# A change to a kernel

A Trainium2 kernel in Tile. Each change is traced through the code before it is run; then its result is given, and at the end why.

## The inputs

From the reference program:

~~~python
D_MODEL = 2048
BATCH = 1
SEQ = 256
DEPTH = 2
GRID_W = 64
CTX_LEN = 256
HEAD_DIM = 128
N_Q_HEADS = 8
N_KV_HEADS = 2
Q_PER_KV = N_Q_HEADS // N_KV_HEADS
ATTN_W = N_Q_HEADS * HEAD_DIM
KV_W = N_KV_HEADS * HEAD_DIM
Q_BLOCK = 128
ATTN_SCALE = HEAD_DIM ** -0.5
ROPE_THETA = 10000.0
AXIS_DIM = HEAD_DIM // 2
N_FREQ = AXIS_DIM // 2
CONV_CH = 1024
CONV_WIDTH = 31
CHUNK = 128
SGU_W = D_MODEL
SGU_GROUPS = 8
SGU_GW = SGU_W // SGU_GROUPS
EV_SPLITS = [KV_W, 2 * KV_W, 2 * KV_W + ATTN_W, 2 * KV_W + 2 * ATTN_W,
             2 * KV_W + 2 * ATTN_W + 2 * CONV_CH]
EV_IN = 2 * KV_W + 2 * ATTN_W + 3 * CONV_CH
EV_MIX = ATTN_W + CONV_CH
OD_IN = 3 * SGU_W
N_EVEN = (DEPTH + 1) // 2
N_ODD = DEPTH // 2
EPS = 1e-6
kernel_name = "hybrid_gqa_conformer_sgu_prefix_block"
_first_inputs = setup_inputs
_narrow_inputs = setup_inputs
~~~

The reference program's inputs, by name, type and shape:

~~~text
x: float32 [1, 256, 2048]
c: float32 [1, 2048]
ctx: float32 [1, 256, 2048]
c_ctx: float32 [2048]
ada_w: float32 [2, 2048, 6144]
ada_b: float32 [2, 6144]
norm_g: float32 [2, 2048]
ev_w_in: float32 [1, 2048, 5632]
ev_q_norm: float32 [1, 128]
ev_k_norm: float32 [1, 128]
ev_dw_w: float32 [1, 31, 1024]
ev_dw_b: float32 [1, 1024]
ev_ln_g: float32 [1, 1024]
ev_ln_b: float32 [1, 1024]
ev_w_out: float32 [1, 2048, 2048]
od_w_in: float32 [1, 2048, 6144]
od_ln_g: float32 [1, 2048]
od_ln_b: float32 [1, 2048]
od_ws: float32 [1, 8, 128, 128]
od_bs: float32 [1, 8, 128]
od_w_out: float32 [1, 2048, 2048]
final_g: float32 [2048]
~~~

## The kernel

This version passes the check below. Parts that the changes do not touch are left out, as marked.

~~~python
# ... lines 1 to 3 stand in the diff
import concourse.tile as tile
from concourse import mybir
from concourse.masks import make_identity
from concourse._compat import with_exitstack
F32 = mybir.dt.float32
F32R = mybir.dt.float32r
AF = mybir.ActivationFunctionType
ALU = mybir.AluOpType
AX = mybir.AxisListType
D = 2048
NKB = 16
T = 256
# ... lines 16 to 21 left out
SMALL = {}
_off = 0
for _n, _w in (
    ("ada_b", 96), ("norm_g", 32), ("dw_w", 8 * CW), ("dw_b", 8), ("ln_g", 8), ("ln_b", 8),
    ("od_ln_g", 16), ("od_ln_b", 16), ("final_g", 16), ("cos", 128), ("sin", 128),
):
# ... lines 28 to 43 stand in the diff
    tc: tile.TileContext,
    xT_d: bass.AP,
    cT_d: bass.AP,
    rows_d: bass.AP,
# ... lines 48 to 54 stand in the diff
    w_uz: bass.AP,
    w_out1: bass.AP,
    wsT_d: bass.AP,
    out_d: bass.AP,
):
# ... lines 60 to 70 stand in the diff
    nc.sync.dma_start(rows, rows_d)
    ccol = con.tile([128, NKB, 32], F32, name="ccol")
    nc.gpsimd.memset(ccol, 0.0)
# ... lines 74 to 79 stand in the diff
        o, tot = SMALL[n]
        return small[:, o + i : o + i + (tot if w is None else w)]
    ident = con.tile([128, 128], F32, name="ident")
    make_identity(nc, ident)
    onesD = con.tile([128, 32], F32, name="onesD")
    nc.vector.memset(onesD, 1.0 / D)
    onesC = con.tile([128, 32], F32, name="onesC")
# ... lines 87 to 89 left out
    epsc = con.tile([128, 1], F32, name="epsc")
    nc.vector.memset(epsc, EPS)
    rowh = con.tile([10, 128], F32R, name="rowh")
    rowl = con.tile([10, 128], F32R, name="rowl")
    nc.vector.tensor_copy(rowh, rows)
# ... lines 95 to 103 stand in the diff
        nc.vector.memset(q4[32 * g : 32 * g + 1, :], 1.0)
    def colsum(p, ones, src, n, tot):
        g = n % 4
        nc.tensor.matmul(p[32 * g : 32 * g + 32, :T], ones, src, start=n < 4, stop=n >= tot - 4, tile_position=(0, 32 * g))
    def colsum_all(p):
        r = tmp.tile([128, T], F32, tag="adar", name="csum", bufs=1)
        nc.scalar.copy(r, p[:, :T])
# ... lines 111 to 116 stand in the diff
    xh = [s8(f"xT{i}") for i in range(2)]
    def load_x():
        for i in range(2):
            nc.sync.dma_start(xh[i], xT_d[:, i * 8 : (i + 1) * 8, :])
    def xb(kb):
        return xh[kb // 8][:, kb % 8, :]
    modv = [con.tile([128, 3, NKB], F32, name=f"modv{i}") for i in range(2)]
    modc = con.tile([128, 2, NKB], F32, name="modc")
    class Job:
# ... lines 126 to 149 stand in the diff
            jb.load, jb.split, jb.mm = load, lambda: None, mm
# ... lines 151 to 181 stand in the diff
            eng.tensor_tensor(out=jb.lo.rearrange("p a b -> p (a b)"), in0=jb.raw, in1=hv.bitcast(F32),
# ... lines 183 to 209 stand in the diff
        for n, kp in enumerate(kps):
            def mmf(jb, kp=kp, n=n):
                if n == 0:
                    for i in range(len(hs)):
                        accs[i] = bank("acc")
                for i, (h, ch) in enumerate(hs):
                    for kt in range(2):
                        hh, hl = h(kp * 2 + kt)
                        sl = slice(ch * 128, ch * 128 + 128)
                        s0 = n == 0 and kt == 0
                        s1 = n == len(kps) - 1 and kt == 1
                        nc.tensor.matmul(accs[i], hh[:, sl], jb.hi[:, kt, :], start=s0, stop=False)
                        nc.tensor.matmul(accs[i], hh[:, sl], jb.lo[:, kt, :], start=False, stop=False)
                        nc.tensor.matmul(accs[i], hl[:, sl], jb.hi[:, kt, :], start=False, stop=s1)
                if n == len(kps) - 1:
                    for i in range(len(hs)):
                        post(i, accs[i])
            jobs.append(w_job(src_f(kp), 512, mmf))
    def hook(fn):
        jb = Job()
        jb.kind = "H"
        jb.load = jb.split = lambda: None
        jb.mm = fn
        return jb
    def rms_rB(src_half, name):
        pr = bank("rms")
        for i in range(2):
            sq = s8("sq")
            nc.scalar.activation(sq, src_half[i], AF.Square)
            for k in range(8):
                colsum(pr, onesD, sq[:, k, :], i * 8 + k, 16)
        pr = colsum_all(pr)
# ... lines 242 to 267 stand in the diff
        st["rx"] = rms_rB(xh, "rB0")
    def load_ctx():
        st["cx"] = [s8(f"cT{i}") for i in range(2)]
        for i in range(2):
            nc.sync.dma_start(st["cx"][i], cT_d[:, i * 8 : (i + 1) * 8, :])
# ... lines 273 to 291 stand in the diff
            out.append(x)
            want = (i + 1) * len(b) // len(a)
            out.extend(b[n:want])
# ... lines 295 to 338 stand in the diff
            cv[f"p{i // 2}"] = bank("conv")
        p = cv[f"p{i // 2}"]
        for n in range(t0, t1):
            t = TAPS[n]
            w = sm("dw_w", i * CW + t, 1)
# ... lines 344 to 346 left out
            if n == 0:
                nc.vector.tensor_scalar(out=o, in0=y, scalar1=w, scalar2=sm("dw_b", i, 1), op0=ALU.mult, op1=ALU.add)
            else:
                nc.vector.scalar_tensor_tensor(out=o, in0=y, scalar=w, in1=o, op0=ALU.mult, op1=ALU.add)
# ... lines 351 to 389 stand in the diff
            def post_a(a, i=i, da=da):
                part(da, a, g)
            def post_b(a, i=i, da=da, db=db):
                part(db, a, g)
                if last:
                    cv["g"] = gaT
                    nc.scalar.activation(db, db, AF.Sigmoid)
                    nc.vector.tensor_tensor(out=da, in0=da, in1=db, op=ALU.mult)
# ... lines 398 to 407 stand in the diff
    knb = con.tile([128, 128], F32, name="knb")
    pb = bank("knb_p")
    bcast(pb[:, :128], 1)
    nc.scalar.copy(knb, pb[:, :128])
    rtab = {}
    for nm, g in (("q", qnb), ("k", knb)):
        tt = con.tile([128, 2, 4, 64], F32, name=f"rt_{nm}")
        rtab[nm] = tt
        for c in range(2):
            co, si = sm("cos", c * 64, 64), sm("sin", c * 64, 64)
            for n, (gg, cs) in enumerate(((0, co), (1, si), (0, si), (1, co))):
                nc.vector.tensor_tensor(out=tt[:, c, n, :], in0=g[:, gg * 64 : gg * 64 + 64], in1=cs, op=ALU.mult)
    def rope(dst, src, nm, c, nh):
        def tb(n):
            return rtab[nm][:, c, n : n + 1, :].broadcast_to([128, nh, 64])
# ... lines 423 to 435 stand in the diff
            junk = tmp.tile([128, 128], F32, tag="sqj", name="sqj", bufs=1)
            nc.scalar.activation(junk, src[:, h * 128 : (h + 1) * 128], AF.Square, scale=HD ** -0.5,
                                 accum_out=ssq[:, h : h + 1])
        rsqrt(ssq, ssq)
        if mul is not None:
            nc.vector.tensor_scalar(out=ssq, in0=ssq, scalar1=mul, scalar2=None, op0=ALU.mult)
        return ssq
# ... lines 443 to 453 stand in the diff
            rope(kr, s3, "k", i, 2)
        else:
            nc.vector.tensor_tensor(out=kr, in0=s3, in1=knb.unsqueeze(1).broadcast_to([128, 2, 128]), op=ALU.mult)
        pt = bank("ktp")
        for h in range(2):
            nc.tensor.transpose(pt[:, h * 128 : (h + 1) * 128], kr[:, h, :], ident)
        nc.scalar.copy(at["kT"][:, :, i * 128 : (i + 1) * 128], pt[:, :256].rearrange("p (h k) -> p h k", h=2))
    def rope_q(i, cg):
        if "qT" not in at:
            at["qT"] = s8("qT", (NQ, T))
            at["rq"] = {}
        src = q_sb[:, i, cg * 512 : (cg + 1) * 512]
        at["rq"][i, cg] = head_rstd(src, 4, "qss", HD ** -0.5)
        qr = tmp.tile([128, 4, 128], F32, tag="P", name="qr", bufs=3)
        rope(qr, src.rearrange("p (h d) -> p h d", h=4), "q", i, 4)
        pt = bank("qtp")
        for h in range(4):
            nc.tensor.transpose(pt[:, h * 128 : (h + 1) * 128], qr[:, h, :], ident)
        nc.scalar.copy(at["qT"][:, cg * 4 : cg * 4 + 4, i * 128 : (i + 1) * 128],
                       pt.rearrange("p (h k) -> p h k", h=4))
    def attn_head(kvh, c, hq):
        h = kvh * 4 + hq
        S = bank("S")
# ... lines 477 to 482 left out
        nc.scalar.activation(P, S, AF.Exp, bias=mx[:, 1:2], scale=rq, accum_out=mx[:, 2:3])
# ... lines 484 to 486 left out
    def attn_tr(kvh, c, hq):
# ... lines 488 to 491 left out
        for kc in range(4):
            nc.tensor.transpose(pt[:, kc * 128 : (kc + 1) * 128], P[:, kc * 128 : (kc + 1) * 128], ident)
        nc.scalar.copy(at["PT"][:, :, hq, :], pt.rearrange("p (c q) -> p c q", c=4))
    def attn_pv(kvh, c):
        if "mix" not in at:
# ... lines 497 to 507 stand in the diff
        for p in range(2):
            s = slice(p * 4, p * 4 + 4)
            split_act(at["mix"][:, s, :], at["h"][0][:, s, :], at["h"][1][:, s, :])
    def attn_steps():
        out = []
        todo = [(kvh, c, hq) for kvh in range(NKV) for c in range(2) for hq in range(4)]
        for n in range(len(todo) + 2):
            if n < len(todo):
                out.append(lambda n=n: attn_head(*todo[n]))
            if n >= 2:
                out.append(lambda n=n: attn_tr(*todo[n - 2]))
                if n % 4 == 1:
                    out.append(("za", lambda n=n: attn_pv(*todo[n - 2][:2])))
        out.append(("za", attn_fin))
        return out
# ... lines 523 to 525 left out
    def out_part(w, l, h, fin, kbs, last):
        segs = []
        for cg in range(8):
            js = []
            def post(a, cg=cg):
                for b in range(2):
                    kb = 2 * cg + b
                    nc.vector.scalar_tensor_tensor(out=xb(kb), in0=a[:, b * T : (b + 1) * T],
                                                   scalar=modv[l][:, 2, kb : kb + 1], in1=xb(kb), op0=ALU.mult,
# ... lines 535 to 541 stand in the diff
    def rms_acc(key):
        def fin(cg):
            if cg == 0:
                l1[key] = bank("rms1")
# ... lines 546 to 551 stand in the diff
    def rstd_of(key, name):
        rB = tmp.tile([128, T], F32, tag="rB", name=name, bufs=2)
        rsqrt(rB, colsum_all(l1[key])[:, :T])
        return rB
    def prep1():
# ... lines 557 to 562 left out
    def h1(kb):
        a, b = l1["h"][kb // 8]
        return a[:, kb % 8, :], b[:, kb % 8, :]
    def v_part():
        js = []
        for cg in range(4):
            def post(i, a, cg=cg):
                if cg == 0:
                    l1[f"v{i}"] = s8(f"v{i}", (2048,))
                    l1[f"st{i}"] = con.tile([128, 4, 6], F32, name=f"bst{i}")
# ... lines 573 to 585 left out
    def sgu_const():
# ... lines 587 to 591 left out
        for j in range(2):
            pb = bank("bs_p")
# ... lines 594 to 601 left out
    def sgu_mixed(i):
        if i % 4 == 0:
            l1[f"m{i // 4}"] = s8(f"m{i // 4}")
        pm = bank("sgu")
# ... lines 606 to 619 left out
    def u_part():
        js = []
        for i in range(8):
            def post(a, i=i):
                ub = tmp.tile([128, 2, T], F32, tag="sg", name="ub", bufs=3)
                nc.scalar.activation(ub.rearrange("p a b -> p (a b)"), a, AF.Gelu_apprx_tanh)
# ... lines 626 to 632 stand in the diff
        for i in range(8):
            def post(a, i=i):
                if i % 4 == 0:
                    l1[f"mh{i // 4}"] = (s8("m1h", dt=F32R), s8("m1l", dt=F32R))
                zb = tmp.tile([128, 2, T], F32, tag="sg", name="zb", bufs=3)
                nc.scalar.activation(zb.rearrange("p a b -> p (a b)"), a, AF.Silu)
                s = slice((2 * i) % 8, (2 * i) % 8 + 2)
                m = l1[f"m{i // 4}"][:, s, :]
# ... lines 641 to 647 stand in the diff
        return a[:, kb % 8, :], b[:, kb % 8, :]
    def final():
        rB = rstd_of("r2", "rB2")
        for g in range(4):
# ... lines 652 to 660 stand in the diff
        jb.key = key
        return jb
    def drain(key, n=None):
        k = 0
        while side[key] and (n is None or k < n):
            s = side[key].pop(0)
# ... lines 667 to 700 stand in the diff
    deadline, n = {}, 0
    for j in plan:
        if j.kind == "H":
            if hasattr(j, "key"):
# ... lines 705 to 708 left out
    for j in plan:
# ... lines 710 to 716 left out
        while ns < len(work) and ns < p + SA:
            if id(work[ns]) in pos:
                work[ns].split()
            ns += 1
        j.mm()
        if j.kind == "W":
# ... lines 723 to 729 stand in the diff
def _rows4(w):
    k, c = w.shape
    return np.ascontiguousarray(
        w.reshape(k // 512, 4, 128, c // 256, 256).transpose(3, 0, 2, 1, 4).reshape(c // 256, k // 512, 128, 1024))
def _rows2(w):
    k, c = w.shape
    return np.ascontiguousarray(
        w.reshape(k // 256, 2, 128, c // 512, 512).transpose(3, 0, 2, 1, 4).reshape(c // 512, k // 256, 128, 1024))
def _cols(v):
    return np.ascontiguousarray(v.reshape(-1, 128).T)
def _layout(i):
# ... lines 741 to 747 left out
    w_in = a["ev_w_in"][0][:, perm]
# ... lines 749 to 754 left out
    parts = {
# ... lines 756 to 763 left out
    ccol = np.stack([a["c"][0].reshape(NKB, 128).T, a["c_ctx"].reshape(NKB, 128).T], axis=-1)
    def xt(x):
        return np.ascontiguousarray(x.T.reshape(NKB, 128, T).transpose(1, 0, 2))
    od = a["od_w_in"][0]
# ... lines 768 to 775 stand in the diff
        "wsT": np.ascontiguousarray(a["od_ws"][0].transpose(2, 0, 1)),
    }
def kernel(**inputs):
    import concourse.bacc as bacc
    from concourse.bass_utils import run_bass_kernel_spmd
    arrays = _layout(inputs)
    nc = bacc.Bacc("TRN2", target_bir_lowering=False, num_devices=1)
# ... lines 783 to 789 stand in the diff
    return np.ascontiguousarray(np.asarray(o).transpose(1, 0, 2).reshape(D, T).T)[None]
~~~

## The check

Each version is built for the chip and then run in the instruction-level simulator with its race detector on. The run must end, and the outputs must be finite and agree with the reference within bounds. A version can fail by a data race, a semaphore race, a deadlock, NaN or inf, wrong values, a read of memory that it has not written, or a refusal by the build. The simulator fills memory that was never written with NaN and refuses most reads of bytes that still belong to an earlier tile. Tile gives a tile its slot at its first write; tiles of one tag take their slots in the order in which the code first writes them, while other ready work may be reordered; a deadlock over slots is found when the kernel is built.

## Change 1, to the kernel above

~~~diff
--- before.py
+++ after.py
@@ -1,3 +1,4 @@
+import math
 from contextlib import ExitStack
 import numpy as np
 import concourse.bass as bass
@@ -28,16 +29,27 @@
     SMALL[_n] = (_off, _w)
     _off += _w
 SMALL_W = _off
-RW = 8
+RE = lambda nc: nc.vector
+BANKS = {"acc": "a", "S": "s", "conv": "m", "ada": "m"}
+BUFS = {"a": 4, "s": 1, "m": 3}
+ZG = ()
+P2 = 3
+RW = 7
 LA = 8
 SA = 3
 POOL = 4
-P0 = 66
-P1 = 104
+P0 = 60
+P1 = 116
 NG = 4
-G = 4
-XTRA = 8
-GK = NKB // G
+F0 = 0
+F1 = 16
+PACE = 1.3
+GROUPS = ((0, 2), (2, 2), (4, 4), (8, 4), (12, 4))
+G = len(GROUPS)
+XTRA = (0, 0, 0, 0)
+TSET = ((1, 3072), (1, 4096), (1, 5120))
+NCOLS = [(l, c) for l in range(2) for c in range(0, 6144, 256) if (l, c // 1024 * 1024) not in TSET]
+NOFF = {lc: 256 * n for n, lc in enumerate(NCOLS)}
 @with_exitstack
 def backbone_kernel(
     ctx: ExitStack,
@@ -48,7 +60,10 @@
     ccol_d: bass.AP,
     small_d: bass.AP,
     ada_d: bass.AP,
-    w_kvq: bass.AP,
+    adat_d: bass.AP,
+    crow_d: bass.AP,
+    w_kv: bass.AP,
+    w_q: bass.AP,
     w_gate: bass.AP,
     w_out0: bass.AP,
     w_v: bass.AP,
@@ -60,11 +75,12 @@
     nc = tc.nc
     con = ctx.enter_context(tc.tile_pool(name="con", bufs=1))
     ring = ctx.enter_context(tc.tile_pool(name="ring", bufs=3))
-    big = ctx.enter_context(tc.tile_pool(name="big", bufs=13))
+    big = ctx.enter_context(tc.tile_pool(name="big", bufs=14))
     tmp = ctx.enter_context(tc.tile_pool(name="tmp", bufs=2))
     psum = ctx.enter_context(tc.tile_pool(name="psum", bufs=8, space=bass.MemoryType.PSUM))
     def bank(name):
-        return psum.tile([128, 512], F32, tag="b", name=name)
+        tag = BANKS.get(name, "m")
+        return psum.tile([128, 512], F32, tag=tag, name=name, bufs=BUFS[tag])
     def s8(name, shape=(8, T), dt=F32):
         return big.tile([128] + list(shape), dt, tag="s8", name=name)
     rows = con.tile([10, 128], F32, name="rows")
@@ -74,6 +90,9 @@
     cin = con.tile([128, NKB, 2], F32, name="cin")
     nc.sync.dma_start(cin, ccol_d)
     nc.scalar.activation(ccol[:, :, 0:2], cin, AF.Silu)
+    crow = tmp.tile([4, 512], F32, tag="sg", name="crow", bufs=3)
+    nc.sync.dma_start(crow, crow_d)
+    nc.scalar.activation(crow, crow, AF.Silu)
     small = con.tile([128, SMALL_W], F32, name="small")
     nc.sync.dma_start(small, small_d)
     def sm(n, i=0, w=None):
@@ -95,9 +114,18 @@
     nc.vector.tensor_tensor(out=rowl, in0=rows, in1=rowh.bitcast(F32), op=ALU.subtract)
     sel = con.tile([10, 10], F32R, name="sel")
     nc.vector.tensor_copy(sel, ident[0:10, 0:10])
-    def bcast(dst, n):
-        nc.tensor.matmul(dst, sel[:, n : n + 1].broadcast_to([10, 128]), rowh, start=True, stop=False)
-        nc.tensor.matmul(dst, sel[:, n : n + 1].broadcast_to([10, 128]), rowl, start=False, stop=True)
+    def bcast(dst, n, hi=rowh, lo=rowl, k=10):
+        nc.tensor.matmul(dst, sel[0:k, n : n + 1].broadcast_to([k, 128]), hi, start=True, stop=False)
+        nc.tensor.matmul(dst, sel[0:k, n : n + 1].broadcast_to([k, 128]), lo, start=False, stop=True)
+    cb = s8("cb", (2048,))
+    crh = tmp.tile([4, 512], F32R, tag="sg", name="crh", bufs=3)
+    crl = tmp.tile([4, 512], F32R, tag="sg", name="crl", bufs=3)
+    nc.vector.tensor_copy(crh, crow)
+    nc.vector.tensor_tensor(out=crl, in0=crow, in1=crh.bitcast(F32), op=ALU.subtract)
+    for q in range(4):
+        pb = bank("cb_p")
+        bcast(pb, q, crh, crl, 4)
+        nc.scalar.copy(cb[:, q * 512 : (q + 1) * 512], pb)
     q4 = con.tile([128, 128], F32, name="q4")
     nc.vector.memset(q4, 0.0)
     for g in range(4):
@@ -111,6 +139,9 @@
         o = bank("csum_p")
         nc.tensor.matmul(o[:, :T], q4, r, start=True, stop=True)
         return o
+    wrm = con.tile([128, 1], F32, name="wrm")
+    def warm(func):
+        nc.scalar.activation(wrm, epsc, func)
     def rsqrt(dst, src):
         nc.scalar.activation(dst, src, AF.Sqrt, bias=epsc)
         nc.vector.reciprocal(dst, dst)
@@ -126,24 +157,56 @@
         raw = None
         pool = False
     def ada_jobs(l, c0, cw):
+        return adat_jobs(l, c0) if (l, c0) in TSET else adan_jobs(l, c0, cw)
+    def adat_jobs(l, c0):
         js = []
-        nk, w = 1024 // cw, cw // 4
+        n = TSET.index((l, c0))
+        res = con.tile([128, 8, 2], F32, name=f"adat{n}")
+        for t in range(8):
+            for q in range(2):
+                jb = Job()
+                jb.kind = "A"
+                def load(jb=jb, t=t, q=q):
+                    jb.raw = ring.tile([128, 1024], F32, tag="raw", name="traw", bufs=RW)
+                    nc.sync.dma_start(jb.raw, adat_d[n, t, q])
+                def mm(jb=jb, t=t, q=q):
+                    nc.vector.scalar_tensor_tensor(
+                        out=jb.raw, in0=jb.raw, scalar=1.0, in1=cb[:, q * 1024 : (q + 1) * 1024], op0=ALU.mult,
+                        op1=ALU.mult, accum_out=res[:, t, q : q + 1])
+                    if t == 7 and q == 1:
+                        kind, k0 = c0 // D, (c0 % D) // 128
+                        dst = modv[l][:, kind, k0 : k0 + 8]
+                        nc.vector.tensor_tensor(out=dst, in0=res[:, :, 0], in1=res[:, :, 1], op=ALU.add)
+                        nc.vector.tensor_tensor(out=dst, in0=dst, in1=sm("ada_b", l * 48 + c0 // 128, 8), op=ALU.add)
+                        if kind == 1:
+                            nc.vector.scalar_tensor_tensor(out=dst, in0=dst, scalar=1.0,
+                                                           in1=sm("norm_g", l * NKB + k0, 8), op0=ALU.add, op1=ALU.mult)
+                jb.load, jb.split, jb.mm = load, lambda: None, mm
+                js.append(jb)
+        return js
+    def adan_jobs(l, c0, cw):
+        js = []
+        nk = 1024 // cw
+        w = max(128, cw // 4)
+        nq = cw // w
         st8 = {}
         for u in range(NKB // nk):
             jb = Job()
             jb.kind = "A"
             def load(jb=jb, u=u):
                 jb.raw = ring.tile([128, nk, cw], F32, tag="raw", name="araw", bufs=RW)
+                d0 = NOFF[l, c0 // 256 * 256] + c0 % 256
                 nc.sync.dma_start(
-                    jb.raw, ada_d[l, u * nk * 128 : (u + 1) * nk * 128, c0 : c0 + cw].rearrange("(a p) c -> p a c", p=128))
+                    jb.raw, ada_d[u * nk * 128 : (u + 1) * nk * 128, d0 : d0 + cw].rearrange("(a p) c -> p a c", p=128))
             def mm(jb=jb, u=u):
                 if u == 0:
                     st8["p"] = bank("ada")
                 for a in range(nk):
                     kb = u * nk + a
-                    for g in range(4):
+                    for q in range(nq):
+                        g = q + nq * (kb % (4 // nq))
                         nc.tensor.matmul(st8["p"][32 * g : 32 * g + 32, :w], ccol[:, kb, :],
-                                         jb.raw[:, a, g * w : (g + 1) * w], start=kb == 0, stop=kb == NKB - 1,
+                                         jb.raw[:, a, q * w : (q + 1) * w], start=kb < 4 // nq, stop=kb >= NKB - 4 // nq,
                                          tile_position=(0, 32 * g))
                 if u == NKB // nk - 1:
                     ada_fin(l, c0, cw, st8["p"])
@@ -151,31 +214,33 @@
             js.append(jb)
         return js
     def ada_fin(l, c0, cw, p):
-        w = cw // 4
+        w = max(128, cw // 4)
+        nq, nb = cw // w, w // 128
         r = tmp.tile([128, 256], F32, tag="adar", name="adar", bufs=1)
         nc.scalar.copy(r[:, :w], p[:, :w])
         pt = bank("adat")
-        nb = w // 128
         for b in range(nb):
             nc.tensor.transpose(pt[:, b * 128 : (b + 1) * 128], r[:, b * 128 : (b + 1) * 128], ident)
         kind, k0 = c0 // D, (c0 % D) // 128
         for i in range(2 if l == 0 and kind < 2 else 1):
-            dst = (modc if i else modv[l])[:, kind, k0 : k0 + 4 * nb].rearrange("p (g b) -> p g b", b=nb)
+            dst = (modc if i else modv[l])[:, kind, k0 : k0 + nq * nb].rearrange("p (g b) -> p g b", b=nb)
             src = pt[:, : nb * 128].rearrange("p (b g x) -> p g b x", g=4, x=32)[:, :, :, i]
-            ab = sm("ada_b", l * 48 + c0 // 128, 4 * nb).rearrange("p (g b) -> p g b", b=nb)
-            nc.vector.tensor_tensor(out=dst, in0=src, in1=ab, op=ALU.add)
+            prev = sm("ada_b", l * 48 + c0 // 128, nq * nb).rearrange("p (g b) -> p g b", b=nb)
+            for k in range(4 // nq):
+                nc.vector.tensor_tensor(out=dst, in0=src[:, k * nq : (k + 1) * nq], in1=prev, op=ALU.add)
+                prev = dst
             if kind == 1:
-                ng = sm("norm_g", l * NKB + k0, 4 * nb).rearrange("p (g b) -> p g b", b=nb)
+                ng = sm("norm_g", l * NKB + k0, nq * nb).rearrange("p (g b) -> p g b", b=nb)
                 nc.vector.scalar_tensor_tensor(out=dst, in0=dst, scalar=1.0, in1=ng, op0=ALU.add, op1=ALU.mult)
-    def w_job(src, width, mmf):
+    def w_job(src, width, mmf, tot=1024):
         jb = Job()
         jb.kind = "W"
         def load():
-            jb.raw = ring.tile([128, 1024], F32, tag="raw", name="raw", bufs=RW)
+            jb.raw = ring.tile([128, tot], F32, tag="raw", name="raw", bufs=RW)
             nc.sync.dma_start(jb.raw, src)
         def split():
-            jb.hi = ring.tile([128, 1024 // width, width], F32R, tag="whi", name="whi")
-            jb.lo = ring.tile([128, 1024 // width, width], F32R, tag="wlo", name="wlo")
+            jb.hi = ring.tile([128, tot // width, width], F32R, tag="whi", name="whi")
+            jb.lo = ring.tile([128, tot // width, width], F32R, tag="wlo", name="wlo")
             hv = jb.hi.rearrange("p a b -> p (a b)")
             nc.scalar.activation(hv, jb.raw, AF.Copy)
             eng = nc.gpsimd if jb.pool else nc.vector
@@ -183,27 +248,28 @@
                               op=ALU.subtract)
         jb.load, jb.split, jb.mm = load, split, lambda: mmf(jb)
         return jb
-    def w_rows(jobs, src_f, kbs, h, accs, first, last, post):
-        kqs = sorted({kb // 4 for kb in kbs})
-        for n, kq in enumerate(kqs):
-            def mmf(jb, kq=kq, n=n):
+    def w_rows(jobs, src, kbs, h, post):
+        accs = {}
+        parts = [(kq, [kb % 4 for kb in kbs if kb // 4 == kq]) for kq in sorted({kb // 4 for kb in kbs})]
+        for n, (kq, kts) in enumerate(parts):
+            def mmf(jb, kq=kq, n=n, kts=kts):
                 if n == 0:
                     accs["t"] = bank("acc")
                 a = accs["t"]
-                for kt in range(4):
-                    kb = kq * 4 + kt
-                    hh, hl = h(kb)
+                for kt in kts:
+                    hh, hl = h(kq * 4 + kt)
+                    k = kt - kts[0]
                     for b in range(2):
                         o = a[:, b * T : (b + 1) * T]
-                        wh, wl = jb.hi[:, kt, b * 128 : (b + 1) * 128], jb.lo[:, kt, b * 128 : (b + 1) * 128]
-                        end = n == len(kqs) - 1 and kt == 3
-                        nc.tensor.matmul(o, wh, hh, start=(n == 0 and kt == 0 and b == 0), stop=False,
+                        wh, wl = jb.hi[:, k, b * 128 : (b + 1) * 128], jb.lo[:, k, b * 128 : (b + 1) * 128]
+                        end = n == len(parts) - 1 and kt == kts[-1]
+                        nc.tensor.matmul(o, wh, hh, start=(n == 0 and kt == kts[0] and b == 0), stop=False,
                                          skip_group_check=True)
                         nc.tensor.matmul(o, wh, hl, start=False, stop=False, skip_group_check=True)
                         nc.tensor.matmul(o, wl, hh, start=False, stop=end, skip_group_check=True)
-                if n == len(kqs) - 1:
+                if n == len(parts) - 1:
                     post(a)
-            jobs.append(w_job(src_f(kq), 256, mmf))
+            jobs.append(w_job(src[kq][:, kts[0] * 256 : (kts[-1] + 1) * 256], 256, mmf, len(kts) * 256))
     def w_cols(jobs, src_f, kbs, hs, post):
         kps = sorted({kb // 2 for kb in kbs})
         accs = {}
@@ -242,26 +308,27 @@
         rB = tmp.tile([128, T], F32, tag="rB", name=name, bufs=2)
         rsqrt(rB, pr[:, :T])
         return rB
+    def split_act(src, hi, lo):
+        nc.scalar.activation(hi, src, AF.Copy)
+        nc.vector.tensor_tensor(out=lo, in0=src, in1=hi.bitcast(F32), op=ALU.subtract)
     def make_h(src_f, rB, shift, scale, hh, hl, kbs, m=8):
         for k0 in range(kbs[0], kbs[-1] + 1, 2):
             t = tmp.tile([128, 2, T], F32, tag="ht", name="ht", bufs=3)
             nc.vector.tensor_tensor(out=t, in0=src_f(k0), in1=rB.unsqueeze(1).broadcast_to([128, 2, T]), op=ALU.mult)
             for k in range(2):
                 kb = k0 + k
-                nc.scalar.activation(hh[:, kb % m, :], t[:, k, :], AF.Identity, bias=shift[:, kb : kb + 1],
-                                     scale=scale[:, kb : kb + 1])
-                nc.scalar.activation(t[:, k, :], t[:, k, :], AF.Identity, bias=shift[:, kb : kb + 1],
-                                     scale=scale[:, kb : kb + 1])
+                nc.vector.tensor_scalar(out=t[:, k, :], in0=t[:, k, :], scalar1=scale[:, kb : kb + 1],
+                                        scalar2=shift[:, kb : kb + 1], op0=ALU.mult, op1=ALU.add)
             s = slice(k0 % m, k0 % m + 2)
-            nc.vector.tensor_tensor(out=hl[:, s, :], in0=t, in1=hh[:, s, :].bitcast(F32), op=ALU.subtract)
+            split_act(t, hh[:, s, :], hl[:, s, :])
     side = {"attn": [], "conv": []}
     q_sb = s8("q_sb", (2, 1024))
-    kv_sb = s8("kv_sb", (4, 512))
-    zaT = s8("zaT")
-    zbT = s8("zbT")
+    zT = {}
     gaT = s8("gaT")
     gbT = s8("gbT")
     h0 = {}
+    at = {}
+    cv = {}
     hc = {}
     st = {}
     def stats0():
@@ -273,19 +340,24 @@
     def statsc():
         st["rc"] = rms_rB(st["cx"], "rBc")
     def prep_x(g):
-        h0[g] = s8("h0", (2, GK, T), F32R)
-        make_h(lambda k: xh[k // 8][:, k % 8 : k % 8 + 2, :], st["rx"], modv[0][:, 0], modv[0][:, 1], h0[g][:, 0],
-               h0[g][:, 1], range(g * GK, g * GK + GK), GK)
-    def prep_c(g):
-        hc[g] = s8("hc", (2, GK, T), F32R)
-        make_h(lambda k: st["cx"][k // 8][:, k % 8 : k % 8 + 2, :], st["rc"], modc[:, 0], modc[:, 1], hc[g][:, 0],
-               hc[g][:, 1], range(g * GK, g * GK + GK), GK)
+        k0, n = GROUPS[g]
+        if k0 % 4 == 0:
+            st["h"] = s8("h0", (2, 4, T), F32R)
+        h = st["h"]
+        for kb in range(k0, k0 + n):
+            h0[kb] = (h[:, 0, kb % 4, :], h[:, 1, kb % 4, :])
+        make_h(lambda k: xh[k // 8][:, k % 8 : k % 8 + 2, :], st["rx"], modv[0][:, 0], modv[0][:, 1], h[:, 0], h[:, 1],
+               range(k0, k0 + n), 4)
+    def prep_c(kq):
+        h = s8("hc", (2, 4, T), F32R)
+        for kb in range(kq * 4, kq * 4 + 4):
+            hc[kb] = (h[:, 0, kb % 4, :], h[:, 1, kb % 4, :])
+        make_h(lambda k: st["cx"][k // 8][:, k % 8 : k % 8 + 2, :], st["rc"], modc[:, 0], modc[:, 1], h[:, 0], h[:, 1],
+               range(kq * 4, kq * 4 + 4), 4)
     def hx(kb):
-        a = h0[kb // GK]
-        return a[:, 0, kb % GK, :], a[:, 1, kb % GK, :]
+        return h0[kb]
     def hcx(kb):
-        a = hc[kb // GK]
-        return a[:, 0, kb % GK, :], a[:, 1, kb % GK, :]
+        return hc[kb]
     def weave(a, b):
         out, n = [], 0
         for i, x in enumerate(a):
@@ -295,44 +367,72 @@
             n = want
         return out + b[n:]
     def ada_group(g):
-        return weave(ada_jobs(0, g * GK * 128, GK * 128), ada_jobs(0, D + g * GK * 128, GK * 128))
+        k0, n = GROUPS[g]
+        return weave(adan_jobs(0, k0 * 128, n * 128), adan_jobs(0, D + k0 * 128, n * 128))
     def part(dst, a, g):
         if g == 0:
             nc.scalar.copy(dst, a)
         else:
             nc.vector.tensor_tensor(out=dst, in0=a, in1=dst, op=ALU.add)
-    def kvq_part(g, cgs):
+    def kv_part():
+        js = []
+        accs = {}
+        for kq in range(4):
+            js.append(hook(lambda kq=kq: prep_c(kq)))
+            for cg in range(2):
+                def mmf(jb, cg=cg, kq=kq):
+                    for i, h in enumerate((hx, hcx)):
+                        if kq == 0:
+                            accs[i, cg] = bank("acc")
+                        for k in range(4):
+                            hh, hl = h(kq * 4 + k)
+                            for c in range(2):
+                                o = accs[i, cg][:, c * 256 : (c + 1) * 256]
+                                sl = slice(c * 128, c * 128 + 128)
+                                end = kq == 3 and k == 3
+                                nc.tensor.matmul(o, hh[:, sl], jb.hi[:, k, :], start=kq == 0 and k == 0 and c == 0,
+                                                 stop=False, skip_group_check=True)
+                                nc.tensor.matmul(o, hh[:, sl], jb.lo[:, k, :], start=False, stop=False,
+                                                 skip_group_check=True)
+                                nc.tensor.matmul(o, hl[:, sl], jb.hi[:, k, :], start=False, stop=end,
+                                                 skip_group_check=True)
+                        if kq == 3:
+                            if "kv" not in at:
+                                at["kv"] = s8("kv_sb", (4, 512))
+                            nc.scalar.copy(at["kv"][:, 2 * i : 2 * i + 2, cg * 256 : (cg + 1) * 256],
+                                           accs[i, cg].rearrange("p (a b) -> p a b", a=2))
+                            if cg == 0:
+                                for c in (2 * i, 2 * i + 1):
+                                    side["attn"].append(lambda c=c: rope_k(c))
+                js.append(w_job(w_kv[cg, kq], 256, mmf))
+        return js
+    def q_part(g):
         js = []
         last = g == G - 1
-        for cg in cgs:
+        for cg in range(2):
             def post(i, a, cg=cg):
-                if cg == 0:
-                    part(kv_sb[:, i, :], a, g)
-                    if last:
-                        side["attn"].append(lambda: rope_k(i))
-                else:
-                    part(q_sb[:, i, (cg - 1) * 512 : cg * 512], a, g)
-                    if last:
-                        side["attn"].append(lambda: rope_q(i, cg - 1))
-            hs = [(hx, 0), (hx, 1)] + ([(hcx, 0), (hcx, 1)] if cg == 0 else [])
-            w_cols(js, lambda kp, cg=cg: w_kvq[cg, kp], range(g * GK, g * GK + GK), hs, post)
-            if cg == 2 and last:
-                js.append(hook(lambda: side["attn"].extend(attn_steps())))
+                part(q_sb[:, i, cg * 512 : (cg + 1) * 512], a, g)
+                if last:
+                    side["attn"].append(lambda: rope_q(i, cg))
+            w_cols(js, lambda kp, cg=cg: w_q[cg, kp], range(GROUPS[g][0], sum(GROUPS[g])), [(hx, 0), (hx, 1)], post)
         return js
-    def z_part(g, which):
+    def z_part(which, g=None):
         js = []
-        dst = zaT if which == 0 else zbT
+        kbs = range(16) if g is None else range(GROUPS[g][0], sum(GROUPS[g]))
         for i in range(4):
             cg = (0 if which == 0 else 12) + i
-            accs = {}
             def post(a, i=i):
-                d = dst[:, 2 * i : 2 * i + 2, :].rearrange("p a b -> p (a b)")
-                part(d, a, g)
-                if g == G - 1:
-                    nc.scalar.activation(d, d, AF.Silu)
-            w_rows(js, lambda kq, cg=cg: w_gate[cg, kq], range(g * GK, g * GK + GK), hx, accs, True, True, post)
+                if which not in zT:
+                    zT[which] = s8(f"z{which}T")
+                d = zT[which][:, 2 * i : 2 * i + 2, :].rearrange("p a b -> p (a b)")
+                if g is None:
+                    nc.scalar.activation(d, a, AF.Silu)
+                else:
+                    part(d, a, g)
+                    if g == G - 1:
+                        nc.scalar.activation(d, d, AF.Silu)
+            w_rows(js, w_gate[cg], kbs, hx, post)
         return js
-    cv = {}
     TAPS = [PAD] + [t for t in range(CW) if t != PAD]
     def conv_taps(i, t0, t1):
         if i % 2 == 0 and t0 == 0:
@@ -351,39 +451,38 @@
         if i % 2 == 1 and t1 == CW:
             cv["y"] = cv["g"]
             nc.scalar.copy(cv["y"][:, i - 1 : i + 1, :].rearrange("p a b -> p (a b)"), p)
-    def conv_mean():
+    def conv_stats():
         pm = bank("cmean")
-        for i in range(8):
-            colsum(pm, onesC, cv["y"][:, i, :], i, 8)
+        for b in range(8):
+            colsum(pm, onesC, cv["y"][:, b, :], b, 8)
         pm = colsum_all(pm)
-        nc.vector.tensor_tensor(out=cv["y"], in0=cv["y"],
-                                in1=pm[:, :T].unsqueeze(1).broadcast_to([128, 8, T]), op=ALU.subtract)
-    def conv_var():
-        sq = s8("sq")
-        nc.scalar.activation(sq, cv["y"], AF.Square)
         pv = bank("cvar")
-        for i in range(8):
-            colsum(pv, onesC, sq[:, i, :], i, 8)
-        pv = colsum_all(pv)
+        for p in range(4):
+            y = cv["y"][:, 2 * p : 2 * p + 2, :]
+            nc.vector.tensor_tensor(out=y, in0=y, in1=pm[:, :T].unsqueeze(1).broadcast_to([128, 2, T]),
+                                    op=ALU.subtract)
+            sq = tmp.tile([128, 2, T], F32, tag="sg", name="csq", bufs=3)
+            nc.scalar.activation(sq, y, AF.Square)
+            for b in range(2):
+                colsum(pv, onesC, sq[:, b, :], 2 * p + b, 8)
+        warm(AF.Sqrt)
         cv["r"] = tmp.tile([128, T], F32, tag="rB", name="rBv", bufs=2)
-        rsqrt(cv["r"], pv[:, :T])
+        rsqrt(cv["r"], colsum_all(pv)[:, :T])
+        warm(AF.Silu)
         cv["h"] = (s8("mBh", dt=F32R), s8("mBl", dt=F32R))
     def conv_fin(p):
-        s = slice(p * 4, p * 4 + 4)
+        s = slice(p * 2, p * 2 + 2)
         y = cv["y"][:, s, :]
-        nc.vector.tensor_tensor(out=y, in0=y, in1=cv["r"].unsqueeze(1).broadcast_to([128, 4, T]), op=ALU.mult)
-        for i in range(p * 4, p * 4 + 4):
+        nc.vector.tensor_tensor(out=y, in0=y, in1=cv["r"].unsqueeze(1).broadcast_to([128, 2, T]), op=ALU.mult)
+        for i in range(p * 2, p * 2 + 2):
             nc.scalar.activation(cv["y"][:, i, :], cv["y"][:, i, :], AF.Silu, bias=sm("ln_b", i, 1),
                                  scale=sm("ln_g", i, 1))
-        nc.vector.tensor_tensor(out=y, in0=y, in1=zbT[:, s, :], op=ALU.mult)
+        nc.vector.tensor_tensor(out=y, in0=y, in1=zT[1][:, s, :], op=ALU.mult)
         split_act(y, cv["h"][0][:, s, :], cv["h"][1][:, s, :])
-    def split_act(src, hi, lo):
-        nc.scalar.activation(hi, src, AF.Copy)
-        nc.vector.tensor_tensor(out=lo, in0=src, in1=hi.bitcast(F32), op=ALU.subtract)
     def glu_part(g):
         js = []
         last = g == G - 1
-        kbs = range(g * GK, g * GK + GK)
+        kbs = range(GROUPS[g][0], sum(GROUPS[g]))
         for i in range(4):
             da = gaT[:, 2 * i : 2 * i + 2, :].rearrange("p a b -> p (a b)")
             db = gbT[:, 2 * i : 2 * i + 2, :].rearrange("p a b -> p (a b)")
@@ -398,10 +497,10 @@
                     for b in (2 * i, 2 * i + 1):
                         for t0 in range(0, CW, 4):
                             side["conv"].append(lambda b=b, t0=t0: conv_taps(b, t0, min(CW, t0 + 4)))
-            w_rows(js, lambda kq, i=i: w_gate[4 + i, kq], kbs, hx, {}, True, True, post_a)
-            w_rows(js, lambda kq, i=i: w_gate[8 + i, kq], kbs, hx, {}, True, True, post_b)
+            w_rows(js, w_gate[4 + i], kbs, hx, post_a)
+            w_rows(js, w_gate[8 + i], kbs, hx, post_b)
         return js
-    qnb = con.tile([128, 128], F32, name="qnb")
+    qnb = tmp.tile([128, 128], F32, tag="sqj", name="qnb", bufs=1)
     pb = bank("qnb_p")
     bcast(pb[:, :128], 0)
     nc.scalar.copy(qnb, pb[:, :128])
@@ -423,13 +522,12 @@
         e, o = src[:, :, 0:64], src[:, :, 64:128]
         t1 = tmp.tile([128, nh, 64], F32, tag="rp1", name="rp1", bufs=1)
         t2 = tmp.tile([128, nh, 64], F32, tag="rp2", name="rp2", bufs=1)
-        nc.vector.tensor_tensor(out=t1, in0=e, in1=tb(0), op=ALU.mult)
-        nc.vector.tensor_tensor(out=t2, in0=o, in1=tb(1), op=ALU.mult)
-        nc.vector.tensor_tensor(out=dst[:, :, 0:64], in0=t1, in1=t2, op=ALU.subtract)
-        nc.vector.tensor_tensor(out=t1, in0=e, in1=tb(2), op=ALU.mult)
-        nc.vector.tensor_tensor(out=t2, in0=o, in1=tb(3), op=ALU.mult)
-        nc.vector.tensor_tensor(out=dst[:, :, 64:128], in0=t1, in1=t2, op=ALU.add)
-    at = {}
+        RE(nc).tensor_tensor(out=t1, in0=e, in1=tb(0), op=ALU.mult)
+        RE(nc).tensor_tensor(out=t2, in0=o, in1=tb(1), op=ALU.mult)
+        RE(nc).tensor_tensor(out=dst[:, :, 0:64], in0=t1, in1=t2, op=ALU.subtract)
+        RE(nc).tensor_tensor(out=t1, in0=e, in1=tb(2), op=ALU.mult)
+        RE(nc).tensor_tensor(out=t2, in0=o, in1=tb(3), op=ALU.mult)
+        RE(nc).tensor_tensor(out=dst[:, :, 64:128], in0=t1, in1=t2, op=ALU.add)
     def head_rstd(src, n, name, mul=None):
         ssq = tmp.tile([128, n], F32, tag=name, name=name, bufs=4)
         for h in range(n):
@@ -443,11 +541,11 @@
     def rope_k(i):
         if "kT" not in at:
             at["kT"] = con.tile([128, NKV, 512], F32, name="kT")
-        src = kv_sb[:, i, 0:256]
+        src = at["kv"][:, i, 0:256]
         r = head_rstd(src, 2, "kss")
-        kr = tmp.tile([128, 2, 128], F32, tag="kr", name="kr")
+        kr = tmp.tile([128, 2, 128], F32, tag="kr", name="kr", bufs=1)
         for h in range(2):
-            nc.vector.tensor_scalar(out=kv_sb[:, i, h * 128 : (h + 1) * 128], in0=kv_sb[:, i, h * 128 : (h + 1) * 128],
+            nc.vector.tensor_scalar(out=at["kv"][:, i, h * 128 : (h + 1) * 128], in0=at["kv"][:, i, h * 128 : (h + 1) * 128],
                                     scalar1=r[:, h : h + 1], scalar2=None, op0=ALU.mult)
         s3 = src.rearrange("p (h d) -> p h d", h=2)
         if i < 2:
@@ -497,11 +595,11 @@
             at["mix"] = s8("mixA")
         o = bank("O")
         for kc in range(4):
-            nc.tensor.matmul(o, kv_sb[:, kc, 256 + kvh * 128 : 384 + kvh * 128],
+            nc.tensor.matmul(o, at["kv"][:, kc, 256 + kvh * 128 : 384 + kvh * 128],
                              at["PT"][:, kc, :, :].rearrange("p h q -> p (h q)"), start=kc == 0, stop=kc == 3)
         s = slice(kvh * 4, kvh * 4 + 4)
         t = slice(c * 128, c * 128 + 128)
-        nc.vector.tensor_tensor(out=at["mix"][:, s, t], in0=o.rearrange("p (h q) -> p h q", h=4), in1=zaT[:, s, t],
+        nc.vector.tensor_tensor(out=at["mix"][:, s, t], in0=o.rearrange("p (h q) -> p h q", h=4), in1=zT[0][:, s, t],
                                 op=ALU.mult)
     def attn_fin():
         at["h"] = (s8("mAh", dt=F32R), s8("mAl", dt=F32R))
@@ -535,7 +633,7 @@
                                                    op1=ALU.add)
                 if last:
                     fin(cg)
-            w_rows(js, lambda kq, cg=cg: w[cg, kq], kbs, h, {}, True, True, post)
+            w_rows(js, w[cg], kbs, h, post)
             segs += js
         return segs
     l1 = {}
@@ -546,6 +644,11 @@
             sq = tmp.tile([128, 2, T], F32, tag="sg", name="sq2", bufs=3)
             s = slice((2 * cg) % 8, (2 * cg) % 8 + 2)
             nc.scalar.activation(sq, xh[cg // 4][:, s, :], AF.Square)
+            if key == "r2":
+                for kb in (2 * cg, 2 * cg + 1):
+                    nc.scalar.activation(xb(kb), xb(kb), AF.Copy, scale=sm("final_g", kb, 1))
+            if cg == 6:
+                warm(AF.Sqrt)
             for b in range(2):
                 colsum(l1[key], onesD, sq[:, b, :], 2 * cg + b, 16)
         return fin
@@ -626,7 +729,7 @@
                 sgu_mixed(i)
                 m = l1[f"m{i // 4}"][:, (2 * i) % 8 : (2 * i) % 8 + 2, :]
                 nc.vector.tensor_tensor(out=m, in0=m, in1=ub, op=ALU.mult)
-            w_rows(js, lambda kq, i=i: w_uz[i, kq], range(16), h1, {}, True, True, post)
+            w_rows(js, w_uz[i], range(16), h1, post)
         return js
     def z1_part():
         js = []
@@ -641,7 +744,7 @@
                 nc.vector.tensor_tensor(out=m, in0=m, in1=zb, op=ALU.mult)
                 hi, lo = l1[f"mh{i // 4}"]
                 split_act(m, hi[:, s, :], lo[:, s, :])
-            w_rows(js, lambda kq, i=i: w_uz[8 + i, kq], range(16), h1, {}, True, True, post)
+            w_rows(js, w_uz[8 + i], range(16), h1, post)
         return js
     def hm1(kb):
         a, b = l1[f"mh{kb // 8}"]
@@ -652,9 +755,6 @@
             s = slice((g * 4) % 8, (g * 4) % 8 + 4)
             o = xh[g // 2][:, s, :]
             nc.vector.tensor_tensor(out=o, in0=o, in1=rB.unsqueeze(1).broadcast_to([128, 4, T]), op=ALU.mult)
-            for k in range(4):
-                kb = g * 4 + k
-                nc.scalar.activation(xb(kb), xb(kb), AF.Copy, scale=sm("final_g", kb, 1))
             nc.sync.dma_start(out_d[:, g * 4 : g * 4 + 4, :], o)
     def need(key):
         jb = hook(lambda: drain(key))
@@ -667,34 +767,36 @@
             (s[1] if isinstance(s, tuple) else s)()
             k += 1
     g0 = ada_group(0)
-    n = len(g0) // 2
-    plan = g0[:n] + [hook(load_x), hook(stats0)] + g0[n:] + [hook(load_ctx), hook(lambda: prep_x(0))]
+    plan = [hook(load_x)] + g0 + [hook(stats0), hook(lambda: prep_x(0))]
     gate0 = ada_jobs(0, 2 * D, 1024) + ada_jobs(0, 2 * D + 1024, 1024)
     ada1 = [j for c in range(4) for j in ada_jobs(1, c * 1024, 1024)]
     extra = gate0 + ada1
-    for g in range(G - 1):
-        body = kvq_part(g, (1, 2)) + z_part(g, 0) + z_part(g, 1) + glu_part(g)
-        body += ([hook(statsc)] if g == 0 else []) + [hook(lambda g=g: prep_c(g))] + kvq_part(g, (0,))
-        more, extra = extra[:XTRA], extra[XTRA:]
-        plan += weave(body, ada_group(g + 1) + more) + [hook(lambda g=g: prep_x(g + 1))]
+    for g in range(G):
+        body = q_part(g) + glu_part(g)
+        for w in ZG:
+            body += z_part(w, g)
+        if g < G - 1:
+            more, extra = extra[: XTRA[g]], extra[XTRA[g] :]
+            plan += weave(body, ada_group(g + 1) + more) + [hook(lambda g=g: prep_x(g + 1))]
     za_ready = hook(lambda: st.__setitem__("za", True))
-    conv_tail = hook(lambda: side["conv"].extend([conv_mean, conv_var, lambda: conv_fin(0), lambda: conv_fin(1)]))
+    conv_tail = hook(lambda: side["conv"].extend([conv_stats] + [lambda p=p: conv_fin(p) for p in range(4)]))
     o0a = out_part(w_out0, 0, hm, None, range(8), False)
     o0b = out_part(w_out0, 0, hm, rms_acc("r1"), range(8, 16), True)
-    glu = glu_part(G - 1)
-    kvq = [hook(lambda: prep_c(G - 1))] + kvq_part(G - 1, (0, 1, 2))
-    zs = z_part(G - 1, 0) + [za_ready] + z_part(G - 1, 1) + [conv_tail]
-    body = glu[:NG] + kvq + glu[NG:] + zs + [need("attn")] + o0a + [need("conv")] + o0b
-    plan += weave(body, extra)
-    plan += [hook(prep1), hook(sgu_const)]
+    kv = [hook(load_ctx), hook(statsc)] + kv_part() + [hook(lambda: side["attn"].extend(attn_steps()))]
+    zs = ([] if 0 in ZG else z_part(0)) + [za_ready] + ([] if 1 in ZG else z_part(1)) + [conv_tail]
+    body += kv + zs + [need("attn")] + o0a
+    nb = (len(extra) - F0) * len(body) // (len(body) + len(o0b))
+    plan += weave(body, extra[:nb]) + [need("conv")] + extra[nb : nb + F0] + weave(o0b, extra[nb + F0 :])
     late1 = ada_jobs(1, 2 * D, 1024) + ada_jobs(1, 2 * D + 1024, 1024)
     s1 = out_part(w_out1, 1, hm1, rms_acc("r2"), range(16), True)
+    plan += [hook(prep1), hook(sgu_const)] + late1[:F1]
+    late1 = late1[F1:]
     plan += weave(v_part() + u_part() + z1_part(), late1)
     plan += s1 + [hook(final)]
     nw = 0
     for j in plan:
         if j.kind == "W":
-            j.pool = P0 <= nw < P1 and nw % 4 < POOL
+            j.pool = P0 <= nw < P1 and nw % 4 < P2
             nw += 1
     work = [j for j in plan if j.kind != "H"]
     pos = {id(j): n for n, j in enumerate(work)}
@@ -723,7 +825,7 @@
             for key in ("attn", "conv"):
                 ahead = [n for k, n in deadline.items() if k == key and n > p]
                 left = sum(x.kind == "W" for x in work[p + 1 : ahead[0]]) if ahead else 0
-                for _ in range(-(-len(side[key]) // max(1, left))):
+                for _ in range(math.ceil(PACE * len(side[key]) / max(1, left))):
                     if side[key] and isinstance(side[key][0], tuple) and side[key][0][0] == "za" and "za" not in st:
                         break
                     drain(key, 1)
@@ -768,8 +870,11 @@
     return {
         "xT": xt(a["x"][0]), "cT": xt(a["ctx"][0]), "rows": np.ascontiguousarray(rows),
         "ccol": np.ascontiguousarray(ccol), "small": np.ascontiguousarray(small),
-        "ada": a["ada_w"],
-        "w_kvq": _rows2(w_in[:, :1536]), "w_gate": _rows4(w_in[:, 1536:]), "w_out0": _rows4(a["ev_w_out"][0]),
+        "ada": np.concatenate([a["ada_w"][l][:, c : c + 256] for l, c in NCOLS], axis=1),
+        "adat": np.stack([a["ada_w"][l][:, c : c + 1024].T.reshape(8, 128, 2, 1024).transpose(0, 2, 1, 3)
+                          for l, c in TSET]),
+        "crow": a["c"].reshape(4, 512),
+        "w_kv": _rows4(w_in[:, :512]), "w_q": _rows2(w_in[:, 512:1536]), "w_gate": _rows4(w_in[:, 1536:]), "w_out0": _rows4(a["ev_w_out"][0]),
         "w_v": _rows2(od[:, 2048:4096]),
         "w_uz": _rows4(np.concatenate([od[:, :2048], od[:, 4096:]], axis=1)),
         "w_out1": _rows4(a["od_w_out"][0]),
@@ -783,7 +888,7 @@
     args = [nc.dram_tensor(n, v.shape, mybir.dt.from_np(v.dtype), kind="ExternalInput").ap()
             for n, v in arrays.items()]
     args.append(nc.dram_tensor("out_0_dram", (128, NKB, T), F32, kind="ExternalOutput").ap())
-    with tile.TileContext(nc) as tc:
+    with tile.TileContext(nc, schedule_with_timeline_sim=True) as tc:
         backbone_kernel(tc, *args)
     r = run_bass_kernel_spmd(nc, [arrays], core_ids=[0])
     o = r.results[0]["out_0_dram"]
~~~

### Trace

1. Hunks in order.
- Constants: PSUM tags a/s/m with 4/1/3 slots, `RW` 7, `GROUPS` of 2,2,4,4,4 k-blocks, `TSET`, `NCOLS`, `NOFF`.
- `big` 13→14 slots. `bank` picks its tag by name.
- `crow`, `crh`, `crl` on tag "sg". `cb` on "s8", filled by `bcast` with k=4.
- `warm` into `wrm`. New `adat_jobs` on VectorE with `accum_out`. `adan_jobs` and `ada_fin` spread k over quadrants.
- `w_job(tot)`, and `w_rows` with partial kq.
- `make_h` uses `tensor_scalar` and `split_act`. `prep_x`/`prep_c` work per kb.
- `kv_part`, `q_part`, `z_part` with lazy `zT` and `at["kv"]`.
- `conv_stats` merged. `qnb` moves to "sqj". `kr` gets bufs=1.
- The `final_g` scale moves into `fin`.
- New plan, pacing, layout and scheduler flag.

2. PSUM total. 4+1+3 = 8 banks. SBUF: `big` +8 KiB, raw ring −4 KiB, `kr` −1 KiB, `qnb` −0.5 KiB. Net growth is about 2.5 KiB, and the total cannot be formed because other tiles are left out.

3. `cb`. The "sg" tag has three slots and `crow`, `crh`, `crl` are live together, so it fits exactly. `sel[0:4, q]` picks row q of the silu'd c, so `cb[:, q*512:]` holds c[q*512..] on all partitions. `adat_d[n,t,q]` is W.T rows t*128.. and k range q*1024.., which matches `cb[:, q*1024:(q+1)*1024]`. `res[:,t,0]+res[:,t,1]` gives column c0+t*128+p. For (1,3072): kind 1, k0 = 8, bias offset 48+24. These indices agree.

4. `adan_jobs` with cw=256. Here nk=4, w=128, nq=2, g = q+2*(kb%2). `start=kb < 2` gives kb=0 starting quadrants 0,1 and kb=1 starting 2,3. The Trainium skill's "PSUM — Partial Sum Buffer" states that a start clears only the quadrants written, so the four groups are independent. `ada_fin` adds `src[:,0:2]` to the bias, then `src[:,2:4]`, which sums both parities. cw=512 and cw=1024 give nq=4, the old form. `NOFF`: layer 0 columns and layer 1 columns below 3072 are contiguous in `NCOLS`, so a 1024-wide read from d0 stays on the right columns.

5. `w_rows` for group 0: parts = [(0,[0,1])], columns 0:512, tot 512. Group 1: kts [2,3], columns 512:1024, k = kt−2. Both match `_rows4`. `prep_x(1)` has k0=2 and reuses `st["h"]`, writing slots 2:4 (`k0 % m`).

6. `kv_part`. Four "acc" tiles are opened at kq=0 against 4 slots. Only the first matmul in each bank starts. The c=1 columns then find cleared bits and overwrite. The last GLU accumulators are released by their `post`, which needs no "acc" slot. The chunk index 2i+c keeps x at 0,1 and ctx at 2,3, as `rope_k` expects with `i < 2`.

7. Does tag "m" deadlock? The long holders are the "ada" banks (two at once while `ada_group` weaves its two streams, one in `extra`), the "conv" bank and, in `o0b` and `s1`, "rms1".
- `extra` = gate0 (32 PE jobs) + three 16-job PE groups + 16 VectorE jobs = 96.
- `body` holds 12 W jobs, not more than about 98 entries with `kv`, `zs` and `o0a`. Last-group body is 4+8 = 12, kv is 15, zs is 34, need is 1, `o0a` is 16, total 78. `o0b` is 16.
- nb = 96*78//94 = 79. All PE ada jobs except the last sit before `need("conv")`. Job 79, u=15 of (1,2048), falls just after it, at the start of the `o0b` weave.
- So the "ada" bank for (1,2048), opened at extra[64], stays live until extra[79].

8. Where does `conv_stats` run? `conv_tail` is body entry 60 (0-based), and `weave` places extra[64] near body entry 63.
- `conv_stats` is drained by pacing or at `need("conv")`. It runs only after all tap steps ahead of it in `side["conv"]`.
- Its "m" allocations, in order: cmean; csum_p (pm), with cmean freed by `nc.scalar.copy(r, p)`; cvar; then csum_p for pv.
- pm is released after the p=3 subtract, and cvar is freed by its copy before the second csum_p is written.
- The peak is 2 banks plus ada, which is 3. The last conv bank is freed by the copy into `cv["y"]` before the stats. This fits, with no margin.

9. Other "m" overlap. During ada_fin, the ada bank is freed by its copy before "adat" is written, and "adar" is released after the transposes. With conv and ada both held, one slot serves ktp, qtp, O, rms and csum_p in turn.
- `statsc` runs `rms_rB` while ada and conv may both be live. "rms" takes the third slot.
- `colsum_all` copies it to "adar", which frees it, and csum_p reuses the slot.
- In `o0b`, "rms1" opens at cg 0. ada (1,2048) finishes after the first `o0b` job, so the peak is at most 2.
- "S" has one slot and is read by Exp within `attn_head`. Part of that function is left out.

10. Gate timing. `modv[0][:,2]` comes from extra[0:32], woven by body entry 32. `o0a` starts at entry 62, so the write comes first. `modv[1]` kinds 0 and 1 finish in the `o0b` weave, before `prep1`. `late1` finishes before `s1`.

11. Tag "s8", 14 slots. Held from the start: `cb` (until `late1`), `xh`×2, `q_sb`, `gaT`, `gbT`, and h0×4, which is 10.
- `gbT` is freed after the last GLU post, leaving 9.
- cx×2 makes 11, and sq is transient at 12.
- qT is allocated when `rope_q` drains, and `q_sb` is then freed after four ropes.
- hc tiles: one per kq, each freed after its two jobs, so about 13. kv_sb at kq=3 reaches at most 14.
- In zs: cb, xh2, gaT, h0×4, qT, kv, z0, mix, z1 = 13. `PT`'s allocation is left out.
- `attn_fin` needs two more. They come from qT and kv, released after the last head and last pv.
- After zs, h0×4 are freed before mBh/mBl.
The count is tight but shows no cycle.

12. Moved `final_g`. In `fin`, Square reads x before the Copy scales it, and Tile orders the write after the read. rB multiplies later, and the two scalings commute. Each cg's `post` is the last update of those kb, because `s1` has one pass.

13. `qnb` on "sqj". It is read only for `rtab`, before any `junk`. `zT[0]` exists before the "za" steps, which are gated by `za_ready`. `warm` reads `epsc`, which is memset.

14. Weighing. No certain fault follows from the printed lines. The possible one is a slot deadlock at build on "m" or "s8", both at their limit and dependent on the partly omitted driver loop. Next comes SBUF space. The riskiest new access is the four-bank kv accumulation, closed by `start=kq == 0 and k == 0 and c == 0`. A pass is forecast, with moderate confidence.

Verdict before the run: it passes the check (chance of passing: 60 in 100).

### Result

The version passed the check.

## Why change 1 passed

A near version produced NaN or inf:

~~~text
NonfiniteError: adat_318 has 256 nan elements, 50%
~~~

From that version to this one (the hunks that bear on the fault; 2 others are left out):

~~~diff
--- before.py
+++ after.py
@@ -187,5 +187,7 @@
     def adan_jobs(l, c0, cw):
         js = []
-        nk, w = 1024 // cw, cw // 4
+        nk = 1024 // cw
+        w = max(128, cw // 4)
+        nq = cw // w
         st8 = {}
         for u in range(NKB // nk):
@@ -202,7 +204,8 @@
                 for a in range(nk):
                     kb = u * nk + a
-                    for g in range(4):
+                    for q in range(nq):
+                        g = q + nq * (kb % (4 // nq))
                         nc.tensor.matmul(st8["p"][32 * g : 32 * g + 32, :w], ccol[:, kb, :],
-                                         jb.raw[:, a, g * w : (g + 1) * w], start=kb == 0, stop=kb == NKB - 1,
+                                         jb.raw[:, a, q * w : (q + 1) * w], start=kb < 4 // nq, stop=kb >= NKB - 4 // nq,
                                          tile_position=(0, 32 * g))
                 if u == NKB // nk - 1:
@@ -212,19 +215,21 @@
         return js
     def ada_fin(l, c0, cw, p):
-        w = cw // 4
+        w = max(128, cw // 4)
+        nq, nb = cw // w, w // 128
         r = tmp.tile([128, 256], F32, tag="adar", name="adar", bufs=1)
         nc.scalar.copy(r[:, :w], p[:, :w])
         pt = bank("adat")
-        nb = max(1, w // 128)
         for b in range(nb):
             nc.tensor.transpose(pt[:, b * 128 : (b + 1) * 128], r[:, b * 128 : (b + 1) * 128], ident)
         kind, k0 = c0 // D, (c0 % D) // 128
         for i in range(2 if l == 0 and kind < 2 else 1):
-            dst = (modc if i else modv[l])[:, kind, k0 : k0 + 4 * nb].rearrange("p (g b) -> p g b", b=nb)
+            dst = (modc if i else modv[l])[:, kind, k0 : k0 + nq * nb].rearrange("p (g b) -> p g b", b=nb)
             src = pt[:, : nb * 128].rearrange("p (b g x) -> p g b x", g=4, x=32)[:, :, :, i]
-            ab = sm("ada_b", l * 48 + c0 // 128, 4 * nb).rearrange("p (g b) -> p g b", b=nb)
-            nc.vector.tensor_tensor(out=dst, in0=src, in1=ab, op=ALU.add)
+            prev = sm("ada_b", l * 48 + c0 // 128, nq * nb).rearrange("p (g b) -> p g b", b=nb)
+            for k in range(4 // nq):
+                nc.vector.tensor_tensor(out=dst, in0=src[:, k * nq : (k + 1) * nq], in1=prev, op=ALU.add)
+                prev = dst
             if kind == 1:
-                ng = sm("norm_g", l * NKB + k0, 4 * nb).rearrange("p (g b) -> p g b", b=nb)
+                ng = sm("norm_g", l * NKB + k0, nq * nb).rearrange("p (g b) -> p g b", b=nb)
                 nc.vector.scalar_tensor_tensor(out=dst, in0=dst, scalar=1.0, in1=ng, op0=ALU.add, op1=ALU.mult)
     def w_job(src, width, mmf, tot=1024):
~~~

The tightest place is the first two entries of `GROUPS`. They have two k-blocks each, so `adan_jobs` runs with cw = 256. In the kernel before the change `GK * 128` was 512, so `cw // 4` was 128 and covered what the transpose reads.

The rule comes from the code and the check: every column that `nc.tensor.transpose` reads from `r` and `src` reads afterwards must first be written, and memory that was never written is NaN.

In the near version `w = cw // 4` is 64. `nc.scalar.copy(r[:, :w], p[:, :w])` writes 64 columns, while `nb = max(1, w // 128)` transposes `r[:, 0:128]`. Columns 64 to 127 become partitions 64 to 127 of the "adat" bank. `src` reads 128 partitions × 4 elements = 512, and half of that is 256, which matches "adat_318 has 256 nan elements, 50%". The message does not name the instruction; it is likely the add in `ada_fin`.

Here `w = max(128, cw // 4)` writes all 128 columns. With nq = 2, `g = q + nq * (kb % (4 // nq))` fills all four quadrants, and `start=kb < 4 // nq` starts each one. The Trainium skill's "PSUM — Partial Sum Buffer" states that a start clears bits only in the quadrants it writes. The `for k in range(4 // nq)` loop adds both parities.

On a chip. No chip run of this version is shown, and a pass in the simulator leaves that open.

The trace in hindsight. Step 4 decided it with w=128, nq=2 and per-quadrant starts. It never set the columns written into `r` against the 128 transposed, and step 14 ranked the kv banks as riskier.

False steps:
- Step 8, "near body entry 63": off by one only; extra[64] follows entry 64, since 64·79//78 = 64 and 65·79//78 = 65.
- Step 10, "`modv[1]` kinds 0 and 1 finish in the `o0b` weave": only kind 1 does. Kind 0 comes from extra[32:64] and ends after body entry 63; both still finish before `prep1`.
- Step 11, "Held from the start … h0×4": those tiles are first written in `prep_x` for groups 0, 2, 3 and 4, so the count of 10 holds only by the last group.

The build and run settle the doubts on "m" slots, "s8" slots and SBUF space. Steps 8, 9 and 11 rested on left-out driver and `PT` lines; step 2 formed no total.

To carry over. When a change narrows a column group, compare the width copied out of PSUM with the fixed 128 columns that the following transpose reads. Check also that every quadrant later summed gets its own starting matmul.
